# A change to a kernel

A Trainium2 kernel in raw Bass. Each change is traced through the code before it is run; then its result is given, and at the end why.

## The inputs

From the reference program:

~~~python
D_MODEL = 1024
BATCH = 1
SEQ = 512
DEPTH = 2
HEAD_DIM = 64
NSA_HEADS = 8
NSA_KV_GROUPS = 2
NSA_HPG = NSA_HEADS // NSA_KV_GROUPS
NSA_WIDTH = NSA_HEADS * HEAD_DIM
KV_WIDTH = NSA_KV_GROUPS * HEAD_DIM
CMP_BLOCK = 32
CMP_STRIDE = 16
CMP_HIDDEN = 128
SEL_BLOCK = 64
SEL_TOPK = 16
WINDOW = 512
Q_BLOCK = 128
GM_GROUPS = 8
GM_CHUNK = 128
GM_WIDTH = GM_GROUPS * HEAD_DIM
N_BRANCH = 2
D_FF = 2816
ROPE_THETA = 10000.0
EPS = 1e-6
NEG = -1e30
FORCE = 1e4
IN_SIZES = [NSA_WIDTH, 6 * KV_WIDTH, 3 * NSA_HEADS, 2 * GM_WIDTH, D_MODEL, D_MODEL]
IN_WIDTH = sum(IN_SIZES)
IN_SPLITS = np.cumsum(IN_SIZES)[:-1].tolist()
GRID_W = 64
CTX_LEN = 256
N_MIXERS = 2
N_POOL_GROUPS = 4
POOL_WINDOWS = (2, 4, 8, 16)
POOL_GROUP_DIM = D_MODEL // N_POOL_GROUPS
HEAD_DIM_2 = 128
N_Q_HEADS = D_MODEL // HEAD_DIM_2
N_KV_HEADS = 2
Q_PER_KV = N_Q_HEADS // N_KV_HEADS
QKV_DIM = (N_Q_HEADS + 2 * N_KV_HEADS) * HEAD_DIM_2
D_FF_2 = 4 * D_MODEL
N_MOD = 6
N_POOL_LAYERS = (DEPTH + 1) // 2
def setup_inputs(seed=0):
    out = dict(first_inputs(seed))
    for name, value in second_inputs(seed + 1).items():
        if name != "x":
            out[name + "_2"] = value
    return out
def setup_inputs(seed=0):
    import zlib
    import numpy as np
    out = dict(_drawn_inputs(seed))
    spreads = {}
    factors = {'cmp_pe': 7.724,
     'gm_ln_g': 4.613,
     'gm_ln_b': 4.607,
     'gm_bs': 3.21,
     'b_ada_2': 2.676,
     'g_mix_pre_2': 3.464,
     'g_mix_post_2': 2.702,
     'g_mlp_post_2': 2.881,
     'g_q_2': 8.0,
     'g_k_2': 8.0}
    for name, (base, spread) in spreads.items():
        noise = np.random.default_rng([zlib.crc32(name.encode()), seed]).standard_normal(out[name].shape)
        drawn = base * np.exp(spread * noise) if base else spread * noise
        out[name] = __import__('jax').numpy.asarray(drawn.astype(out[name].dtype))
    for name, factor in factors.items():
        out[name] = (out[name] * factor).astype(out[name].dtype)
    return out
~~~

## The kernel

This version passes the check below. Parts that the changes do not touch are left out, as marked.

~~~python
from contextlib import ExitStack
import numpy as np
import concourse.bass as bass
from concourse import mybir
F32 = mybir.dt.float32
F32R = mybir.dt.float32r
BF16 = mybir.dt.bfloat16
ALU = mybir.AluOpType
ACT = mybir.ActivationFunctionType
AX = mybir.AxisListType.X
D = 1024
KT = 8
# ... lines 13 to 15 left out
NF = 22
NF2 = 32
EPS = 1e-6
NR, NW, NA, NE = 2, 4, 2, 15
# ... lines 20 to 26 left out
def ffn_chunks(nf):
    out, at = [], 0
    while at < nf:
        out.append((at, min(4, nf - at)))
        at += 4
    return out
def plan():
    out = []
    def cols(a, idx, r0, nk, c0, n, w):
        for c in range(c0, c0 + n, w):
            out.append((a, idx, r0, nk, c, min(w, c0 + n - c)))
    def ffn1(l, j):
        cs = ffn_chunks(NF)
        for i, (f0, nf) in enumerate(cs):
            for p in range(0, nf, 2):
                out.append(("ffn_w_in", (l, j), 0, KT, (f0 + p) * 128, 256))
                out.append(("ffn_w_in", (l, j), 0, KT, (NF + f0 + p) * 128, 256))
            for g0, ng in ([cs[i - 1]] if i else []) + ([(f0, nf)] if i == len(cs) - 1 else []):
                cols("ffn_w_out", (l, j), g0 * 128, ng, 0, D, 2048 // ng)
    def ffn2(l, halves):
        cs = ffn_chunks(NF2)
        for i, (f0, nf) in enumerate(cs):
            cols("w_mlp_in_2", (l,), 0, KT, f0 * 128, nf * 128, 256)
            if i == len(cs) - 1 and halves:
                for c0 in (0, 512):
                    for g0, ng in cs[-2:]:
                        out.append(("w_mlp_out_2", (l,), g0 * 128, ng, c0, 512))
# ... lines 54 to 56 left out
    for l in range(2):
# ... lines 58 to 60 left out
        out.append(("mix_w_in", (l,), 0, KT, 1280, 128))
        cols("mix_w_in", (l,), 0, KT, 0, 512, 256)
        cols("mix_w_in", (l,), 0, KT, 1304, 1024, 256)
        for m in range(4):
            out.append(("mix_w_in", (l,), 0, KT, 2328 + 256 * m, 256))
            out.append(("proj_a", (l,), 0, 4, 256 * m, 256))
            out.append(("mix_w_in", (l,), 0, KT, 3352 + 256 * m, 256))
            out.append(("proj_b", (l,), 0, 4, 256 * m, 256))
# ... lines 69 to 71 left out
    def among(start, places):
        for g in (3, 2, 1, 0):
            out.insert(start + places[g], ("w_pool_2", (0,), 256 * g, 2, 0, 256))
    among(ffn_start, POOL_CONTEXT)
    SHARED[0] = ffn_start = len(out)
    ffn2(0, False)
    among(ffn_start, [n + 1 for n in POOLED_STEPS])
    SHARED[1] = len(out)
    ffn2(0, True)
    for n in range(2):
        out.insert(SHARED[1] + KEYS_STEP + 1 + 2 * n, ("w_qkv_2", (0,), 0, KT, 1024 + 256 * n, 256))
    cols("w_qkv_2", (0,), 0, KT, 1024, 256, 256)
    cols("w_qkv_2", (0,), 0, KT, 0, 1024, 256)
    cols("w_qkv_2", (0,), 0, KT, 1280, 256, 256)
    cols("w_o_2", (0,), 0, KT, 0, D, 256)
# ... lines 87 to 92 stand in the diff
        more = 2 if a[:3] == "ffn" and k % 3 == 0 and idx != (1, 1) else 1
        if a[:5] == "w_mlp" and k % 2 == 0:
            more = 2
        if a == "ffn_w_out" and r0 >= 16 * 128 and idx != (1, 1):
            more = 0
        if a == "ffn_w_in" and (c0 == NF * 128 or idx == (1, 1) and c0 % (NF * 128) == 0):
            more = 0
        if a == "mix_w_in" and c0 <= 1280 or a == "w_out" and c0 >= 512:
            more = 0
        if SHARED[0] <= k < SHARED[1] or a == "w_qkv_2":
            more = 0
        if done == 8 * 18 and waited < 2:
            more, waited = 0, waited + 1
        elif done < 8 * 18:
            more = min(more, 8 * 18 - done)
        done = min(total, done + more)
        out.append(done)
# ... lines 110 to 123 left out
def behind_attention(slots):
    out = {}
    for l in range(2):
        k = [s[:2] + (s[4],) for s in slots].index(("mix_w_in", (l,), 256))
        for i in range(NR):
            out[k + NW + i] = l
    return out
class Sem:
    def __init__(self, handle):
        self.handle, self.n, self.at, self.fresh = handle, 0, {}, set()
    def up(self, *event, by=1):
        assert event not in self.fresh, event
        self.fresh.add(event)
        self.n += by
        self.at[event] = self.n
        return self.handle, by
    def landed(self, *event):
        return self.up(*event, by=16)
# ... lines 142 to 144 left out
    def to(self, *event):
        if COUNTING[0]:
            return self.handle, self.at.get(event, 1)
        return self.handle, self.at[event]
# ... lines 149 to 152 left out
    def wait_ge(self, handle, value):
        if value > self.seen.get(id(handle), 0):
            self.seen[id(handle)] = value
            self.q.wait_ge(handle, value)
class Tally:
    def then_inc(self, *_):
        return self
# ... lines 160 to 168 left out
def weave(main, side, pace):
    n, live = 0, [True, True]
    while live[0] or live[1]:
# ... lines 172 to 178 left out
        n += 1
def memory(nc, ctx):
    _, nv = vec_layout()
    names = [0]
    def sb(scope, name, shape, dt=F32, side="left"):
        names[0] += 1
        return scope.enter_context(nc.sbuf_tensor(f"{name}_{names[0]}", shape, dt, side=side))
    M = Space()
    M.h = sb(ctx, "h", [128, KT, S])
    sb(ctx, "pad", [128, 8], side="right")
    lat, con, key = Space(), Space(), Space()
    M.lat, M.con, M.key = lat, con, key
    nn = ExitStack()
    lat.nH = sb(nn, "nH", [128, KT, S], F32R, side="right")
    lat.nL = sb(nn, "nL", [128, KT, S], F32R, side="right")
# ... lines 194 to 200 stand in the diff
    M.der = sb(ctx, "der", [128, 192])
    M.ident = sb(ctx, "ident", [128, 128])
    M.ones = sb(ctx, "ones", [128, 128])
    M.epsc = sb(ctx, "epsc", [128, 16])
    lat.scr = [sb(ctx, f"scr{i}", [128, S]) for i in range(4)]
    M.dummy = sb(ctx, "dummy", [128, 16])
    M.negm = sb(ctx, "negm", [128, 128], BF16)
    M.idb = sb(ctx, "idb", [128, 128], BF16)
    M.cneg = sb(ctx, "cneg", [128, 128], BF16)
    M.rowok = sb(ctx, "rowok", [128, 8])
    M.half = sb(ctx, "half", [128, 8])
    M.ctab = sb(ctx, "ctab", [128, 2, 32])
    M.edge = sb(ctx, "edge", [128, 4, 16])
    M.msk = sb(ctx, "msk", [128, 128])
    lat.rs = sb(ctx, "rs", [128, 16])
    M.banks = [ctx.enter_context(nc.psum_tensor(f"ps{i}", [128, 512], F32)) for i in range(8)]
    with ExitStack() as early:
        M.rows = [sb(early, f"row{j}", [128, 1024], side="right") for j in range(NE)]
    with ExitStack() as ph:
        M.hH = sb(ph, "hH", [128, 2, 4, S], F32R, side="right")
        M.hL = sb(ph, "hL", [128, 2, 4, S], F32R, side="right")
    with ExitStack() as ph:
        M.yaH = sb(ph, "yaH", [128, 4, S], F32R)
        M.yaL = sb(ph, "yaL", [128, 4, S], F32R)
        with ExitStack() as at:
# ... lines 226 to 241 left out
            M.PT = [[sb(at, f"PT{i}", [128, 4, S]) for i in range(2)],
                    [M.raw[i][:, :].rearrange("p (a b) -> p a b", a=4) for i in range(2)]]
# ... lines 244 to 246 left out
        M.ybH = sb(ph, "ybH", [128, 4, S], F32R)
        M.ybL = sb(ph, "ybL", [128, 4, S], F32R)
# ... lines 249 to 255 left out
        M.mH = sb(ph, "mH", [128, 8, S], F32R)
        M.mL = sb(ph, "mL", [128, 8, S], F32R)
    cx = ExitStack()
    M.xc = sb(cx, "xc", [128, KT, C])
    with ExitStack() as bc:
# ... lines 261 to 267 left out
        M.hHc = sb(bc, "hHc", [128, 2, 4, C], F32R)
        M.hLc = sb(bc, "hLc", [128, 2, 4, C], F32R)
        M.mid = [sb(bc, f"mid{i}", [128, 2 * C]) for i in range(4)]
        M.fin = [sb(bc, f"fin{i}", [128, S]) for i in range(2)] + [M.cB[1][:, i * S:i * S + S] for i in range(2)]
        with ExitStack() as sc:
# ... lines 273 to 275 left out
            M.sp = [sb(sc, f"s{i}", [128, S + 16], side="right") for i in range(2)]
    sb(nn, "nH2", [128, KT, S], F32R, side="right")
    sb(nn, "nL2", [128, KT, S], F32R, side="right")
    with ExitStack() as ph:
        M.ma = sb(ph, "ma", [128, KT, S])
        with ExitStack() as sc:
            M.hH2 = sb(sc, "hH2", [128, 2, 4, S], F32R)
            M.hL2 = sb(sc, "hL2", [128, 2, 4, S], F32R)
            key.small = sb(sc, "smallk", [128, 16])
            with ExitStack() as one:
                M.mac = sb(one, "mac", [128, KT, C])
            with ExitStack() as one:
                key.nH = sb(one, "nHk", [128, KT, C], F32R)
    kv = ExitStack()
    M.Vtk = sb(kv, "Vtk", [128, 6, 256], side="right")
    cx.close()
    with ExitStack() as ph:
        key.nL = sb(ph, "nLk", [128, KT, C], F32R)
    with ExitStack() as ph:
        key.sdg, key.vT = ([sb(ph, f"{n}k{i}", [128, C]) for i in range(2)] for n in ("sdg", "vT"))
    key.scr = [M.cB[1][:, i * C:i * C + C] for i in range(4)]
    key.qx, key.ssq = key.scr[1:3], (key.scr[0], key.scr[3])
    key.rs = key.small
    key.srs = key.small[:, :].rearrange("p (a b) -> p a b", a=2)
    with ExitStack() as ph:
        M.Q = sb(ph, "Q", [128, 8, S])
# ... lines 302 to 308 left out
        M.Pb = [sb(ph, f"Pb{i}", [128, T]) for i in range(4)]
        M.PTb = sb(ph, "PTb", [128, 3, 3, S])
        M.st2 = sb(ph, "st2", [128, 4, 8])
        M.rq = sb(ph, "rq", [128, 8, 8])
    kv.close()
    nn.close()
    lat.N, con.N, key.N = S, C, C
    lat.half = []
    for x in range(2):
        half = Space()
        half.N, half.cols, half.stat = S // 2, slice(x * S // 2, (x + 1) * S // 2), M.banks[6 + x]
        half.nH, half.nL, half.scr, half.rs, half.r0 = lat.nH, lat.nL, lat.scr, lat.rs, 8 * x
        lat.half.append(half)
    return M
def build(nc, A, out):
    ctx = ExitStack()
    slots, adas = plan(), ada_plan()
    VEC, NV = vec_layout()
    with ctx:
        M = memory(nc, ctx)
        lat, con, key = M.lat, M.con, M.key
        sems = {}
        def sem(name):
            sems[name] = Sem(ctx.enter_context(nc.semaphore(name)))
            return sems[name]
        ld_vec, ld_id, ld_h, ld_xc = sem("ld_vec"), sem("ld_id"), sem("ld_h"), sem("ld_xc")
# ... lines 335 to 341 stand in the diff
        ld_wT, ld_bsb, ld_tab2 = sem("ld_wT"), sem("ld_bsb"), sem("ld_tab2")
        ld_ln = [sem(f"ld_ln{i}") for i in range(2)]
        st_out = [sem(f"st_out{i}") for i in range(8)]
        mm = sem("mm")
        a_cB, a_whi, a_sq, a_rt = sem("a_cB"), sem("a_whi"), sem("a_sq"), sem("a_rt")
        a_xhi, a_fn, a_hhi, a_ev = sem("a_xhi"), sem("a_fn"), sem("a_hhi"), sem("a_ev")
        a_rot, a_exp, a_yhi, a_gt = sem("a_rot"), sem("a_exp"), sem("a_yhi"), sem("a_gt")
        v_one, v_wlo, v_row, v_mod, v_gain = sem("v_one"), sem("v_wlo"), sem("v_row"), sem("v_mod"), sem("v_gain")
        v_ssum, v_rcp, v_dg, v_xr, v_xlo = sem("v_ssum"), sem("v_rcp"), sem("v_dg"), sem("v_xr"), sem("v_xlo")
        v_pr, v_hlo, v_h, v_rope, v_ylo = sem("v_pr"), sem("v_hlo"), sem("v_h"), sem("v_rope"), sem("v_ylo")
        v_st, v_ev, v_ln, v_mg, v_zero = sem("v_st"), sem("v_ev"), sem("v_ln"), sem("v_mg"), sem("v_zero")
        v_hn, v_pl = sem("v_hn"), sem("v_pl")
        p_aff, p_ks, p_scl, p_wT = sem("p_aff"), sem("p_ks"), sem("p_scl"), sem("p_wT")
        p_pl, p_tab = sem("p_pl"), sem("p_tab")
        banks = M.banks
# ... lines 357 to 367 left out
        def take(*group):
            b = now.order.pop(0)
            now.order.append(b)
            bank_of[group] = b
            before = now.holder.get(b)
            now.holder[b] = group
            if before is None:
# ... lines 375 to 377 left out
            return banks[b], emptied_by[before].to(*before)
        def set_aside(*group):
            now.order.remove(bank_of[group])
        def put_back(*group):
            now.order.append(bank_of[group])
# ... lines 383 to 400 left out
        for b_, l_, m_, a1, a2 in adas:
            for q_ in range(2 if a2 else 1):
                mod_col[(b_, l_, m_, q_)] = c_
                c_ += 8
        def mod(b_, l_, m_, q=0):
            m = mod_col[(b_, l_, m_, q)]
            return M.mods[:, m:m + 8]
        der_col = {}
        def der(*name):
            c = der_col.setdefault(name, 8 * len(der_col))
            return M.der[:, c:c + 8]
        offs, at = [], 0
        for s in slots:
            offs.append(at)
            at += 128 * s[3] * s[5]
        def size(k):
# ... lines 417 to 422 stand in the diff
            now.pe += 1
            pe.wait_ge(*a_whi.to(k))
            pe.wait_ge(*v_wlo.to(k))
            return k
# ... lines 427 to 446 stand in the diff
            return row_plan[k]
        def row_tile(j):
            return M.rows[j] if j < NE else M.araw[j % NA]
        def ld_of(j):
            return ld_row[j].to(j) if j < NE else ld_araw[j % NA].to(j)
        def cond_of(j, q):
            if q == 1:
                return "ctx"
            return "c" if j < 8 * 18 else "c2"
        def rows_act(act, upto):
            for j in range(now.rows["act"], upto):
                if j == 26:
                    act.wait_ge(*ld_cB[1].to("ctx"))
                    act.q.activation(M.cB[1][:, :], M.cB[1][:, :], ACT.Silu).then_inc(*a_cB.up("ctx"))
                if j == 8 * 18:
# ... lines 462 to 465 left out
        def rows_dve(dve, upto):
            for j in range(now.rows["dve"], upto):
                b_, l_, m_, a1, a2 = adas[j // 8]
# ... lines 469 to 471 left out
                for q in kinds:
# ... lines 473 to 476 left out
                    if q == kinds[-1]:
                        if a2:
                            dve.wait_ge(*v_row.to(j, "half", 1))
                        dve.q.scalar_tensor_tensor(
                            out=w[:, :], in0=w[:, :], scalar=1.0, in1=M.cB[q][:, :], op0=ALU.mult, op1=ALU.mult,
                            accum_out=total).then_inc(*v_row.up(j))
                        dve.wait_ge(*v_row.to(j))
                    else:
                        if halved[0] is not None:
                            dve.wait_ge(*v_row.to(*halved[0]))
                        for x in range(2):
                            cut = slice(512 * x, 512 * x + 512)
                            dve.q.scalar_tensor_tensor(
                                out=banks[6 + x][:, :], in0=w[:, cut], scalar=1.0, in1=M.cB[q][:, cut], op0=ALU.mult,
                                op1=ALU.mult, accum_out=M.half[:, x:x + 1]).then_inc(*v_row.up(j, "half", x))
                        dve.wait_ge(*v_row.to(j, "half", 1))
                        dve.q.tensor_tensor(total, M.half[:, 0:1], M.half[:, 1:2], ALU.add).then_inc(*v_row.up(j, 0))
                        halved[0] = (j, 0)
                    if f == 7:
                        bias = V("ada_b", l_ * 72 + m_ * 8) if b_ == 1 else V("b_ada_2", l_ * 48 + m_ * 8)
                        dve.wait_ge(*(v_row.to(j) if q == kinds[-1] else v_row.to(j, 0)))
# ... lines 498 to 500 left out
        def products(pe, k, c, nk, to, xs, ready, group, waits):
            hi, lo = view(M.WH, k), view(M.WL, k)
# ... lines 503 to 514 left out
        def slot_pair(pe, want, N, xs, ready, names):
            k = slot_pe(pe, want)
            for c, name in enumerate(names):
                b, free = take(*name)
                products(pe, k, c, slots[k][3], b[:, 0:N], xs, ready, name, free)
# ... lines 520 to 604 left out
        def norm_act(act, g, p, x, came, busy, shift, ahead=None):
            yield from sums_act(act, g, p, x, came, busy, D)
            if ahead is not None:
                ahead()
# ... lines 609 to 754 left out
        def both_halves_act(act, g, shift, came, ahead):
# ... lines 756 to 763 left out
            for i in range(8):
# ... lines 765 to 770 left out
                split_act(act, ahead(i))
# ... lines 772 to 776 left out
        def both_halves_dve(dve, g, update, gain, ahead):
# ... lines 778 to 786 left out
            for i in range(8):
# ... lines 788 to 795 left out
                split_dve(dve, ahead(i - 1))
# ... lines 797 to 822 left out
        def wide_halves_pe(pe, want, n, g, names):
            ks = [slot_pe(pe, want) for _ in range(n)]
            per = slots[ks[0]][5] // 128
            to = []
            for name in names:
                b, free = take(*name)
                pe.wait_ge(*free)
                to.append(b)
            nk = slots[ks[0]][3]
            for x, p in enumerate(lat.half):
                h = g + "AB"[x]
                for i in range(nk):
# ... lines 835 to 837 left out
                    for j, name in enumerate(names):
                        hi, lo = view(M.WH, ks[j // per]), view(M.WL, ks[j // per])
# ... lines 840 to 852 left out
        def step_act(act, n=1):
            k = now.act
            now.act += n
            split_act(act, k + NW)
            rows_act(act, rows_after(k + n - 1))
        def step_dve(dve, n=1):
            k = now.dve
            now.dve += n
            split_dve(dve, k + NW)
            rows_dve(dve, rows_after(k + n - 1))
        def wide_pe(pe, want, n, N, xs, ready, names):
            ks = [slot_pe(pe, want) for _ in range(n)]
            per = slots[ks[0]][5] // 128
            to = []
            for name in names:
                b, free = take(*name)
                pe.wait_ge(*free)
                to.append(b[:, 0:N])
            nk = slots[ks[0]][3]
            for i in range(nk):
# ... lines 873 to 876 left out
                for j, name in enumerate(names):
                    hi, lo = view(M.WH, ks[j // per]), view(M.WL, ks[j // per])
# ... lines 879 to 886 left out
        def ffn_pe(pe, g, p, src, nf, gated, w_in, w_out, hH, hL, halves=False, open_end=False, lead=0):
            N = p.N
            xs, ready = both_x(src) if halves else normed_x(p, src)
            chunks = ffn_chunks(nf)
            def second(ci):
                o = 0
                while o < 8:
                    n = slots[now.pe][5] // 128
# ... lines 895 to 899 left out
            for ci, (f0, cn) in enumerate(chunks):
                for f in range(0, cn, 2):
# ... lines 902 to 904 left out
                    if ci == 0 and f == 0 and halves:
                        wide_halves_pe(pe, w_in, 2, src, a + b)
# ... lines 907 to 918 left out
        def ffn_act(act, g, p, nf, gated, hH, open_end=False, lead=0):
# ... lines 920 to 929 left out
            def high(ci, f):
# ... lines 931 to 933 left out
                act.q.activation(hH[:, ci % 2, f, :], p.scr[(2 if gated else 0) + f % 2][:, 0:N],
                                 ACT.Copy if gated else ACT.Square).then_inc(*a_hhi.up(g, ci, f))
# ... lines 936 to 1042 left out
        def network_end_pe(g):
            k0, last = now.pe, last_chunk(NF)
            now.pe += 3
            def group(pe, x, o):
# ... lines 1047 to 1049 left out
                parts = [(k0 + o // 4, o % 4, last - 1, f) for f in range(4)] + [(k0 + 2, o, last, f) for f in range(2)]
                for n, (k, cb, ci, f) in enumerate(parts):
                    pe.wait_ge(*a_whi.to(k))
                    pe.wait_ge(*v_wlo.to(k))
                    pe.wait_ge(*a_hhi.to(g, ci, f))
                    pe.wait_ge(*v_hlo.to(g, ci, f))
                    hi, lo = view(M.WH, k)[:, f, 128 * cb:128 * cb + 128], view(M.WL, k)[:, f, 128 * cb:128 * cb + 128]
# ... lines 1057 to 1067 left out
        def output_end_pe(g):
            k0 = now.pe
            now.pe += 4
            def group(pe, x, o):
# ... lines 1072 to 1077 left out
                pe.wait_ge(*a_whi.to(k))
                pe.wait_ge(*v_wlo.to(k))
# ... lines 1080 to 1083 left out
            def four(pe):
                c, to = lat.half[0].cols, []
                for o in range(4):
                    b, free = take(g, "O", 0, o)
                    pe.wait_ge(*free)
                    to.append(b[:, 0:S // 2])
                for part in (range(6), range(6, 8)):
                    for o in range(4):
                        k = k0 + o // 2
                        pe.wait_ge(*a_whi.to(k))
                        pe.wait_ge(*v_wlo.to(k))
                        hi, lo, cc = view(M.WH, k), view(M.WL, k), slice(o % 2 * 128, o % 2 * 128 + 128)
# ... lines 1096 to 1113 left out
        def enter_act(act, l, j):
# ... lines 1115 to 1117 left out
            split_act(act, k0 + NW)
            rows_act(act, rows_after(k0))
            both_halves_act(act, g, mod(1, l, 3 * j), lambda x, i: v_h.to(prev, "O", x, i),
                            output_ahead(k0) if j == 2 else network_ahead(k0))
        def enter_dve(dve, l, j):
# ... lines 1123 to 1125 left out
            split_dve(dve, k0 + NW)
            rows_dve(dve, rows_after(k0))
# ... lines 1128 to 1179 left out
        for ft_, br_, qt_ in PAIRS:
            pair_of.append(tuple(len(UNITS) + x_ for x_ in range(2 if br_ else 1)))
# ... lines 1182 to 1187 left out
        def rope_act(act, g, b, N, rot, free):
# ... lines 1189 to 1191 left out
            for x in range(4):
                d0, s0 = 32 * x, 32 * (x ^ 1)
                t = act.q.activation(rot[d0:d0 + 32, 0:N], b[s0:s0 + 32, 0:N], ACT.Copy)
# ... lines 1195 to 1344 left out
        def copy_act(act, g, dst, src, wait):
# ... lines 1346 to 1348 left out
            act.q.activation(dst, src, ACT.Copy).then_inc(*empties(a_ev, *g))
        def attention1_act(act, g, l):
# ... lines 1351 to 1366 left out
            before = (g, "kv", 2, 0, "sum")
            def queries_act(i):
                nonlocal before
                for j in range(2):
                    rope_act(act, (g, "q", 2 * i + j), bank(g, "q", 2 * i + j), S, rot, [v_rope.to(*before)])
                    before = (g, "q", 2 * i + j, "sum")
# ... lines 1373 to 1388 left out
            before = (g, "kc", "sum")
# ... lines 1390 to 1394 left out
            act.wait_ge(*v_rope.to(*before))
# ... lines 1396 to 1419 left out
        def out1_act(act, g, n):
# ... lines 1421 to 1427 left out
            act.q.activation(y[:, :], banks[6 + ft % 2][:, :], ACT.Copy).then_inc(*a_ev.up(g, "y", ft))
            act.wait_ge(*a_ev.to(g, "y", ft))
            act.q.activation(M.yaH[:, ft, :], y[:, :], ACT.Copy).then_inc(*a_yhi.up(g, ft))
        def attention1_dve(dve, g, l):
            tmp, rot = lat.scr[0], lat.scr[1]
            def blocks(j):
# ... lines 1434 to 1436 left out
                for hf in range(2):
                    for x in range(2):
                        src = M.cm[j][64 * x:64 * x + 64, :].rearrange("p (n l) -> p l n", l=16)[:, :, hf:hf + 31]
# ... lines 1440 to 1445 left out
            def key(i):
# ... lines 1447 to 1499 left out
            for k in (now.split["dve"] - 2, now.split["dve"] - 1):
                dve.wait_ge(*a_whi.to(k))
                dve.wait_ge(*v_wlo.to(k))
# ... lines 1503 to 1515 left out
        def top1_dve(dve, g, u):
            hh, br, qt = UNITS[u]
            dve.wait_ge(*mm.to(g, "s", u))
            if br:
                d = place_of[UNITS[u]]
                i = d % NP
                if d >= NP:
                    dve.wait_ge(*mm.to(g, "t", UNITS.index(DENSE[d - NP])))
# ... lines 1524 to 1574 left out
        def attention1_pool(pool, g, l):
            for i in (1, 2):
# ... lines 1577 to 1580 left out
                if i == 1:
                    pool.wait_ge(*mm.to(g, "hc", 0))
                    pool.q.dma_start(M.cw[:, :, :], A["cw"][l, 1]).then_inc(*ld_cw.landed(l, 1))
# ... lines 1584 to 1631 left out
        def gmlp_act(act, g):
# ... lines 1633 to 1645 left out
            for f in range(4):
                act.wait_ge(*v_ev.to(g, "uv", f))
                act.q.activation(M.ybH[:, f, :], M.vf[:, f, :], ACT.Copy).then_inc(*a_yhi.up(g, "yb", f))
# ... lines 1649 to 1688 left out
        def gmlp_pool(pool, g, l):
            pool.wait_ge(*mm.to(g, "v", 3, 0))
            pool.q.dma_start(M.wT[:, :, :], A["wsT"][l]).then_inc(*ld_wT.landed(l))
            pool.q.dma_start(M.bsb[:, :, :], A["bsb"][l]).then_inc(*ld_bsb.landed(l))
            for i in range(2):
                pool.wait_ge(*v_ylo.to(g, 2 + i))
                pool.q.dma_start(lat.scr[2 + i][:, :], A["lnp"][l][:, i, :]).then_inc(*ld_ln[i].landed(l))
# ... lines 1696 to 1700 left out
        def merged_act(act, g):
            before = [(), ()]
            for m in range(4):
                for which in range(2):
                    last = m == 3 and which
# ... lines 1706 to 1709 left out
                    for f in (2 * m, 2 * m + 1):
                        sg = lat.scr[3 * (f % 2)]
                        act.wait_ge(*mm.to(g, "z", which, f))
                        if before[f % 2]:
                            act.wait_ge(*v_mg.to(*before[f % 2]))
# ... lines 1715 to 1717 left out
                    for f in (2 * m, 2 * m + 1) if which else ():
                        act.wait_ge(*v_mg.to(g, "sum", f))
                        act.q.activation(M.mH[:, f, :], lat.scr[1 + f % 2][:, :], ACT.Copy).then_inc(*a_hhi.up(g, "m", f))
                    if last:
                        step_act(act)
        def merged_dve(dve, g):
            for m in range(4):
                for which in range(2):
                    last, k0 = m == 3 and which, now.dve + 1
# ... lines 1727 to 1770 left out
        def mixer_pool(pool, l):
            g = f"mix{l}"
            def tables_in():
                pool.wait_ge(*mm.to(f"ffn{l}0", "O", 1, 7))
                pool.q.dma_start(M.tab[:, :, :], A["rope1"][:, 2:4, :]).then_inc(*ld_tab.landed(l))
                pool.q.dma_start(M.cw[:, :, :], A["cw"][l, 0]).then_inc(*ld_cw.landed(l, 0))
                pool.q.dma_start(M.pe[:, :, :], A["pe"][l]).then_inc(*ld_pe.landed(l))
                pool.q.dma_start(M.w2[:, :], A["w2"][l]).then_inc(*ld_w2.landed(l))
# ... lines 1779 to 1817 left out
        def pool_sums_pool(pool, g, f, hp, sp, N, state):
            src, lo, hi = hp[:, f, :], 0, N + 16
            grp = f // 2
            pool.wait_ge(*a_xhi.to(g, f))
            for lev in range(grp + 1):
# ... lines 1823 to 1832 left out
                src = d
# ... lines 1834 to 1855 left out
        def pool_high_act(act, g, f, gH, y):
# ... lines 1857 to 1859 left out
            act.q.activation(gH[:, f % 4, :], y, ACT.Copy).then_inc(*a_yhi.up(g, f))
# ... lines 1861 to 1927 left out
        def into_ma(p, ma):
            def sink_of(g):
                def sink(dve, ci, o):
                    src = bank(g, "o", ci, o)[:, 0:p.N]
                    dve.wait_ge(*mm.to(g, "o", ci, o))
                    if ci == 0:
                        dve.q.tensor_copy(ma[:, o, :], src).then_inc(*empties(v_h, g, "o", 0, o))
                    else:
                        dve.wait_ge(*v_h.to(g, "o", ci - 1, o))
                        dve.q.tensor_tensor(ma[:, o, :], ma[:, o, :], src, ALU.add).then_inc(*empties(v_h, g, "o", ci, o))
# ... lines 1938 to 1943 left out
        def second_end_pe(g):
            k0, last = now.pe, last_chunk(NF2)
            now.pe += 4
            def parts(pe, x, o, which, to):
                c, cb = lat.half[x].cols, slice(o % 4 * 128, o % 4 * 128 + 128)
                for n in which:
                    k, ci = k0 + o // 4 * 2 + n, last - 1 + n
                    pe.wait_ge(*a_whi.to(k))
                    pe.wait_ge(*v_wlo.to(k))
# ... lines 1953 to 2003 left out
        def after_turn_pe(pe, want, post, g, names, last={}):
# ... lines 2005 to 2007 left out
            def blocks(x, n, hooks):
                h, c = g + "AB"[x], lat.half[x].cols
                for k in n:
                    pe.wait_ge(*a_whi.to(k0 + k))
                    pe.wait_ge(*v_wlo.to(k0 + k))
# ... lines 2013 to 2306 left out
        def context_pool(pool):
            pool.wait_ge(*mm.to("mix1", "O", 1, 7))
            pool.q.dma_start(M.xc[:, :, :], A["ctxT"]).then_inc(*ld_xc.landed())
# ... lines 2310 to 2331 left out
        def latents_pe(pe):
            for s in range(LATENTS_STEPS):
# ... lines 2334 to 2350 left out
                if s in POOLED_STEPS:
                    pool_out_pe(pe, POOL2, POOLED_STEPS.index(s), M.gH, M.gL, S)
# ... lines 2353 to 2364 left out
        def latents_act(act):
# ... lines 2366 to 2377 left out
            for s in range(LATENTS_STEPS):
# ... lines 2379 to 2389 left out
                if s == 6:
                    act.wait_ge(*mm.to(FIN, "rstd"))
                    act.q.activation(M.fin[0][:, :], bank(FIN, "rstd")[:, :], ACT.Copy).then_inc(*empties(a_ev, FIN, "rstd"))
# ... lines 2393 to 2401 left out
                if s - 1 in POOLED_STEPS:
                    pool_out_act(act, POOL2, POOLED_STEPS.index(s - 1), M.hp, S)
# ... lines 2404 to 2418 left out
        def latents_dve(dve):
# ... lines 2420 to 2433 left out
            for s in range(LATENTS_STEPS):
# ... lines 2435 to 2461 left out
                if 8 <= s < 16:
# ... lines 2463 to 2469 left out
                    pool_mean_dve(dve, POOL2, f, M.hp, M.sp, lat.scr[f % 2][:, :], S,
# ... lines 2471 to 2519 left out
        def latents_pool(pool):
            pooled_pool(pool, POOL2, M.hp, M.sp, S)
            drain(norm_pool(pool, MLP2, lat, mod(2, 0, 3)))
        def head_pe(pe, p, name):
            nt = p.N // 128
            u = HEADS.index(name) % 2
# ... lines 2526 to 2531 left out
        def head_spread_pe(pe, p, name):
            u = HEADS.index(name) % 2
# ... lines 2534 to 2538 left out
        def head_in_act(act, p, name, gain, raw_of):
            n, N = HEADS.index(name), p.N
# ... lines 2541 to 2543 left out
            act.q.activation(p.qx[u][:, 0:N], b[:, 0:N], ACT.Copy, scale=gain).then_inc(*a_ev.up(name, "x"))
            act.q.activation(p.ssq[u][:, 0:N], b[:, 0:N], ACT.Square).then_inc(*empties(a_sq, *raw_of))
            a_sq.again(name)
        def head_root_act(act, p, name):
            u, nt = HEADS.index(name) % 2, p.N // 128
# ... lines 2549 to 2551 left out
        def rise_act(act, name):
            n = HEADS.index(name) - 2
            u = n % 2
            act.wait_ge(*mm.to(name, "raw"))
            if n >= 2:
                act.wait_ge(*mm.to(HEADS[n], "sum"))
            act.q.activation(lat.ssq[u][:, :], bank(name, "raw")[:, :], ACT.Square).then_inc(*a_sq.up(name))
        def rise_pe(pe, name):
            n = HEADS.index(name) - 2
# ... lines 2561 to 2567 left out
        def root_act(act, name):
            n, k = HEADS.index(name) - 2, name[0] == "k"
# ... lines 2570 to 2575 left out
        def turn_head_act(act, name):
            n = HEADS.index(name) - 2
# ... lines 2578 to 2580 left out
            for x in range(4):
                d0, s0 = 32 * x, 32 * (x ^ 1)
                t = act.q.activation(M.rot2[n % 2][d0:d0 + 32, :], bank(name, "raw")[s0:s0 + 32, :], ACT.Copy)
            t.then_inc(*empties(a_rot, name, "raw"))
        def cosines_dve(dve, name):
            n = HEADS.index(name) - 2
# ... lines 2587 to 2590 left out
            dve.q.tensor_tensor(M.tmp2[n % 2][:, :], bank(name, "raw")[:, :], M.tg[:, 0 if n > 1 else 2, :], ALU.mult
                                ).then_inc(*v_hn.up(name, "cos"))
        def turn_head_dve(dve, name, dst):
            n, k = HEADS.index(name) - 2, name[0] == "k"
            tmp, rot = M.tmp2[n % 2][:, :], M.rot2[n % 2][:, :]
            dve.wait_ge(*a_rot.to(name, "raw"))
# ... lines 2597 to 2613 left out
        def head_root_dve(dve, p, name):
            u, nt = HEADS.index(name) % 2, p.N // 128
# ... lines 2616 to 2622 left out
        def head_out_dve(dve, p, name, dst):
            u, N = HEADS.index(name) % 2, p.N
# ... lines 2625 to 2647 left out
        def key_dst(p, i):
            return M.cB[i][:, 0:C] if p is key else M.cB[i][:, C:T]
        def tail_pe(pe):
            g, p = "ctxkey", key
# ... lines 2652 to 2654 left out
            slot_pair(pe, "w_qkv_2", C, xs, ready, [("kc0", "raw"), ("kc1", "raw")])
# ... lines 2656 to 2667 left out
        def tail_act(act):
            g, p = "ctxkey", key
            for j in range(4):
                act.wait_ge(*mm.to("ctxmlp", "acc", j))
                act.q.activation(M.mac[:, 2 * j:2 * j + 2, :], bank("ctxmlp", "acc", j)[:, :].rearrange("p (a b) -> p a b", a=2),
                                 ACT.Copy).then_inc(*empties(a_ev, "ctxmlp", "acc", j))
# ... lines 2674 to 2678 left out
            for name in ("kc0", "kc1"):
                head_in_act(act, p, name, V("g_k_2", 0, 1), (name, "raw"))
# ... lines 2681 to 2686 left out
        def tail_dve(dve):
            g, p = "ctxkey", key
# ... lines 2689 to 2703 left out
            dve.wait_ge(*v_row.to(8 * len(adas) - 1))
# ... lines 2705 to 2710 left out
        def latents_on_act(act):
            for n, name in enumerate(("g_q_2", "g_k_2")):
                for x in range(4):
                    d0, s0 = 32 * x, 32 * (x ^ 1)
                    t = act.q.activation(M.epsc[d0:d0 + 32, 8 + n:9 + n], V(name, 0, 1)[s0:s0 + 32, :], ACT.Copy)
# ... lines 2716 to 2720 left out
        def latents_on_pool(pool):
            def tables():
                pool.wait_ge(*mm.to("latmlp0", "O", 1, 7))
                pool.q.dma_start(M.tab2[:, :, :], A["rope2"]).then_inc(*ld_tab2.landed())
# ... lines 2725 to 2730 left out
        def attention2_pe(pe):
            xs, ready = both_x("latatt")
            early = [name for names in BATCHES[0:3] for name in names]
            def rise(*names):
                if names[0] == "kl0":
                    take("hsum")
                    for group in [("hsum",)] + [(name, "raw") for name in early]:
# ... lines 2738 to 2740 left out
            def back(*names):
                for name in names:
                    put_back(name, "raw")
# ... lines 2744 to 2750 left out
            after_turn_pe(pe, "w_qkv_2", "latmlp0post", "latatt", [(name, "raw") for name in early], {5: lambda: rise("kl0", "kl1")})
# ... lines 2752 to 2754 left out
            block(k, 0, "q4", "raw")
# ... lines 2756 to 2758 left out
            block(k, 1, "q5", "raw")
# ... lines 2760 to 2763 left out
            block(k, 0, "q6", "raw")
            rise("q2", "q3")
            block(k, 1, "q7", "raw")
# ... lines 2767 to 2826 left out
        def attention2_act(act):
            k0 = now.act
            now.act += 6
            split_act(act, k0 + NW)
# ... lines 2831 to 2862 left out
        def out2_act(act, u):
# ... lines 2864 to 2870 left out
            act.q.activation(y[:, :], banks[6 + hh % 2][:, :], ACT.Copy).then_inc(*a_ev.up("y2", hh))
            act.wait_ge(*a_ev.to("y2", hh))
            act.q.activation(lat.nH[:, hh, :], y[:, :], ACT.Copy).then_inc(*a_yhi.up("y2", hh))
        def attention2_dve(dve):
            k0 = now.dve
            now.dve += 6
            split_dve(dve, k0 + NW)
# ... lines 2878 to 2939 left out
        def merge_end_pe():
            k0 = now.pe
            now.pe += 4
            def part(pe, x, o, tiles, to):
                k, c, cc = k0 + o // 2, lat.half[x].cols, slice(o % 2 * 128, o % 2 * 128 + 128)
                pe.wait_ge(*a_whi.to(k))
                pe.wait_ge(*v_wlo.to(k))
                hi, lo = view(M.WH, k), view(M.WL, k)
# ... lines 2948 to 2958 left out
            def begun(pe, o):
                for i in (o, o + 1):
# ... lines 2961 to 2963 left out
                    to.append(b[:, 0:S // 2])
# ... lines 2965 to 2982 left out
        def rest_act(act):
            k0 = now.act
            now.act += 4
            split_act(act, k0 + NW)
            def into(act, x, o):
                act.wait_ge(*mm.to("wo", "O", x, o))
                act.q.activation(M.ma[:, o, lat.half[x].cols], bank("wo", "O", x, o)[:, 0:S // 2], ACT.Copy
# ... lines 2990 to 2992 left out
        def rest_dve(dve):
            k0 = now.dve
            now.dve += 4
            split_dve(dve, k0 + NW)
# ... lines 2997 to 3050 left out
            attention2_dve(dve)
            rest_dve(dve)
        def pool_program(pool):
            pool.wait_ge(*ld_vec.to())
            for l in range(2):
                network_pool(pool, l, 0)
                mixer_pool(pool, l)
                network_pool(pool, l, 1)
            context_pool(pool)
            latents_pool(pool)
            drain(norm_pool(pool, "ctxkey", key, mod(2, 1, 0, 1)))
            latents_on_pool(pool)
            attention2_pool(pool)
            rest_pool(pool)
        late = behind_attention(slots)
# ... lines 3066 to 3083 stand in the diff
            sp.q.dma_start(M.ident[:, :], A["ident"]).then_inc(*ld_id.landed())
            sp.q.dma_start(M.h[:, :, :], A["xT"]).then_inc(*ld_h.landed())
            sp.q.dma_start(M.cB[0][:, :], A["cb"]).then_inc(*ld_cB[0].landed("c"))
            for j in range(16):
                row(j)
            for k in range(NR):
                raw(k)
            sp.q.dma_start(M.negm[:, :], A["negm"]).then_inc(*ld_negm.landed())
            sp.q.dma_start(M.idb[:, :], A["idb"]).then_inc(*ld_idb.landed())
            sp.q.dma_start(M.cneg[:, :], A["cneg"]).then_inc(*ld_cneg.landed())
            sp.q.dma_start(M.rowok[:, 0:4], A["rowok"]).then_inc(*ld_rowok.landed())
            sp.q.dma_start(M.ctab[:, :, :], A["crope"]).then_inc(*ld_ctab.landed())
            sp.q.dma_start(M.msk[:, :], A["msk"]).then_inc(*ld_msk.landed())
            sp.q.dma_start(M.edge[:, :, :], A["edge"]).then_inc(*ld_edge.landed())
            for k in range(NR, NR + NW - 1):
                raw(k)
            loaded, changed = 16, False
            for k in range(len(slots)):
                if loaded == 8 * 18 + 1 and k and row_plan[k - 1] == 8 * 18 and not changed:
                    changed = True
                    sp.wait_ge(*v_row.to(8 * 18 - 1))
# ... lines 3105 to 3111 stand in the diff
                for i in range(8):
                    sp.wait_ge(*v_h.to("latmlp1post" + "AB"[x], i))
                    sp.q.dma_start(out[:, i, p.cols], M.h[:, i, p.cols]).then_inc(*st_out[i].landed(x))
            for i in range(8):
                sp.wait_ge(*st_out[i].to(1))
        COUNTING[0] = True
        begin()
        for program in (pe_program, act_program, dve_program, pool_program, sp_program):
            program(Lane(Tally()))
        assert now.pe == now.act == now.dve == len(slots), (now.pe, now.act, now.dve, len(slots))
        COUNTING[0] = False
        begin()
        block = ctx.enter_context(nc.Block())
        block.tensor(lambda g: pe_program(Lane(g)))
        block.scalar(lambda g: act_program(Lane(g)))
        block.vector(lambda g: dve_program(Lane(g)))
# ... lines 3128 to 3170 left out
def kernel(**inputs):
# ... lines 3172 to 3189 left out
    for a, idx, r0, nk, c0, n in plan():
# ... lines 3191 to 3194 left out
        parts.append(b.reshape(-1))
    arrays["wst"] = np.concatenate(parts)
    parts = []
    for b_, l, m, _, _ in ada_plan():
        w = I["ada_w" if b_ == 1 else "w_ada_2"][l][:, m * 1024:(m + 1) * 1024]
        parts.append(w.T.reshape(8, 128, 1024))
# ... lines 3201 to 3224 left out
~~~

## The check

Each version is built for the chip and then run in the instruction-level simulator with its race detector on. The run must end, and the outputs must be finite and agree with the reference within bounds. A version can fail by a data race, a semaphore race, a deadlock, NaN or inf, wrong values, a read of memory that it has not written, or a refusal by the build. The simulator fills memory that was never written with NaN and refuses most reads of bytes that still belong to an earlier tile. The race detector takes semaphore waits and drains, with what follows from them, as order. Queue order serves between TensorE's matmuls and transposes, except in the row-tile case below; on another engine it does not order a compute instruction's write after an earlier compute instruction's read, whatever the distance. It also counts as data races, when nothing orders them, two engines on one PSUM bank and 32-partition quadrant, reads included; two matmuls from different row tiles of one tiling mode into one bank and quadrant; and two Pool instructions in which different Q7 cores both read or both write the same 16 partitions, the cores being counted from each operand's start partition. A wait on an engine's compute instruction covers its earlier compute instructions. Most reads of SBUF or PSUM bytes last written under another tensor's name are refused, padding included.

## Change 1, to the kernel above

~~~diff
--- before.py
+++ after.py
@@ -87,6 +87,14 @@
     ffn2(1, True)
     return out
 SHARED = [0, 0]
+def raw_buffers(slots):
+    last, use, before = [-1] * (NR + 1), [], []
+    for k in range(len(slots)):
+        b = min(range(NR + 1 if SHARED[0] + 5 <= k < SHARED[1] - 4 else NR), key=lambda x: last[x])
+        use.append(b)
+        before.append(last[b])
+        last[b] = k
+    return use, before, use.index(NR), last[NR]
 def row_steps(slots, total):
     done, out, waited = 16, [], 0
     for k, (a, idx, r0, nk, c0, n) in enumerate(slots):
@@ -194,7 +202,8 @@
     M.raw = [sb(ctx, f"raw{i}", [128, 2048]) for i in range(NR)]
     M.WH = [sb(ctx, f"WH{i}", [128, 2048], F32R) for i in range(NW)]
     M.WL = [sb(ctx, f"WL{i}", [128, 2048], F32R) for i in range(NW)]
-    M.araw = [sb(ctx, f"araw{i}", [128, 1024]) for i in range(NA)]
+    M.raw.append(sb(ctx, "araw", [128, 1024 * NA]))
+    M.araw = [M.raw[NR][:, 1024 * i:1024 * i + 1024] for i in range(NA)]
     M.cB = [sb(ctx, f"cB{i}", [128, 1024]) for i in range(2)]
     M.vec = sb(ctx, "vec", [128, (nv + 15) // 16 * 16])
     M.mods = sb(ctx, "mods", [128, 38 * 8])
@@ -335,7 +344,7 @@
         ld_cB = [sem(f"ld_cB{i}") for i in range(2)]
         ld_row = [sem(f"ld_row{i}") for i in range(NE)]
         ld_araw = [sem(f"ld_araw{i}") for i in range(NA)]
-        ld_raw = [sem(f"ld_raw{i}") for i in range(NR)]
+        ld_raw = [sem(f"ld_raw{i}") for i in range(NR + 1)]
         ld_negm, ld_idb, ld_cneg, ld_rowok = sem("ld_negm"), sem("ld_idb"), sem("ld_cneg"), sem("ld_rowok")
         ld_ctab, ld_msk, ld_edge = sem("ld_ctab"), sem("ld_msk"), sem("ld_edge")
         ld_tab, ld_cw, ld_pe, ld_w2 = sem("ld_tab"), sem("ld_cw"), sem("ld_pe"), sem("ld_w2")
@@ -417,6 +426,7 @@
             return slots[k][3] * slots[k][5]
         def view(t, k):
             return t[k % NW][:, 0:size(k)].rearrange("p (k c) -> p k c", k=slots[k][3])
+        raw_use, raw_before, first_third, last_third = raw_buffers(slots)
         def slot_pe(pe, want):
             k = now.pe
             assert slots[k][0] == want, (slots[k], want)
@@ -427,20 +437,20 @@
         def split_act(act, upto):
             for k in range(now.split["act"], min(upto, len(slots))):
                 n = size(k)
-                act.wait_ge(*ld_raw[k % NR].to(k))
+                act.wait_ge(*ld_raw[raw_use[k]].to(k))
                 if k >= NW:
                     act.wait_ge(*mm.to("slot", k - NW))
-                act.q.activation(M.WH[k % NW][:, 0:n], M.raw[k % NR][:, 0:n], ACT.Copy).then_inc(*a_whi.up(k))
+                act.q.activation(M.WH[k % NW][:, 0:n], M.raw[raw_use[k]][:, 0:n], ACT.Copy).then_inc(*a_whi.up(k))
                 now.split["act"] = k + 1
         def split_dve(dve, upto):
             for k in range(now.split["dve"], min(upto, len(slots))):
                 n = size(k)
                 now.split["dve"] = k + 1
-                dve.wait_ge(*ld_raw[k % NR].to(k))
+                dve.wait_ge(*ld_raw[raw_use[k]].to(k))
                 if k >= NW:
                     dve.wait_ge(*mm.to("slot", k - NW))
                 dve.wait_ge(*a_whi.to(k))
-                dve.q.tensor_tensor(M.WL[k % NW][:, 0:n], M.raw[k % NR][:, 0:n], M.WH[k % NW][:, 0:n].bitcast(F32),
+                dve.q.tensor_tensor(M.WL[k % NW][:, 0:n], M.raw[raw_use[k]][:, 0:n], M.WH[k % NW][:, 0:n].bitcast(F32),
                                     ALU.subtract).then_inc(*v_wlo.up(k))
         row_plan = row_steps(slots, 8 * len(adas))
         def rows_after(k):
@@ -3066,18 +3076,24 @@
         def sp_program(sp):
             def raw(k):
                 n = size(k)
-                if k >= NR:
-                    sp.wait_ge(*a_whi.to(k - NR))
-                    sp.wait_ge(*v_wlo.to(k - NR))
+                if raw_before[k] >= 0:
+                    sp.wait_ge(*a_whi.to(raw_before[k]))
+                    sp.wait_ge(*v_wlo.to(raw_before[k]))
+                if k == first_third:
+                    sp.wait_ge(*v_row.to(row_plan[k] - 1))
                 if k in late:
                     sp.wait_ge(*mm.to(f"mix{late[k]}", "v", 3, 2))
                 src = A["wst"][offs[k]:offs[k] + 128 * n].rearrange("(p n) -> p n", p=128)
-                sp.q.dma_start(M.raw[k % NR][:, 0:n], src).then_inc(*ld_raw[k % NR].landed(k))
+                b = raw_use[k]
+                sp.q.dma_start(M.raw[b][:, 0:n], src).then_inc(*ld_raw[b].landed(k))
             def row(j):
                 if j == 26:
                     sp.q.dma_start(M.cB[1][:, :], A["cbc"]).then_inc(*ld_cB[1].landed("ctx"))
                 if j >= NE + NA:
                     sp.wait_ge(*v_row.to(j - NA))
+                if j in (row_plan[first_third], row_plan[first_third] + 1):
+                    sp.wait_ge(*a_whi.to(last_third))
+                    sp.wait_ge(*v_wlo.to(last_third))
                 ld = ld_row[j] if j < NE else ld_araw[j % NA]
                 sp.q.dma_start(row_tile(j)[:, :], A["ast"][j]).then_inc(*ld.landed(j))
             sp.q.dma_start(M.vec[:, 0:NV], A["vec"]).then_inc(*ld_vec.landed())
@@ -3105,7 +3121,8 @@
                     sp.q.dma_start(M.cB[0][:, :], A["cb2"]).then_inc(*ld_cB[0].landed("c2"))
                 if k + NR + NW - 1 < len(slots):
                     raw(k + NR + NW - 1)
-                while loaded < min(rows_after(k) + NA - 1, 8 * len(adas)):
+                ahead = 0 if row_plan[k] == row_plan[first_third] and k < last_third - 3 else NA - 1
+                while loaded < min(rows_after(k) + ahead, 8 * len(adas)):
                     row(loaded)
                     loaded += 1
             for x, p in enumerate(lat.half):
~~~

### Trace

1. Hunks in the diff's order.
   - `raw_buffers` assigns each weight slot a raw buffer: two in general, three for `SHARED[0] + 5 <= k < SHARED[1] - 4`.
   - `memory`: the two `araw` tensors of 1024 fp32 columns become one of 2048, appended as `M.raw[2]`; `M.araw` becomes two slices of it.
   - `ld_raw` grows to three semaphores.
   - `split_act` and `split_dve` index `M.raw` and `ld_raw` through `raw_use[k]`.
   - `raw(k)` waits on `raw_before[k]`, and for `first_third` also on `v_row`.
   - `row(j)` for the first two rows after the borrowed span waits on `last_third`.
   - The SP loop holds back row prefetch through `ahead`.

2. Buffer assignment, first trips. All `last` are -1, so k=0 takes 0 and k=1 takes 1. At k=2, `last` is 0 and 1, so buffer 0 is taken, with before 0. This equals `k % NR` with wait k-2 until the span. `SHARED` is set by `plan()`, and `slots, adas = plan(), ada_plan()` runs before `raw_buffers(slots)`, so the values are present.

3. The span. Write S0 for `SHARED[0]`. `ffn2(0, False)` has 8 chunks with two `w_mlp_in_2` slots each. The second-matmul slots are partly unprinted; 16 of 512 columns fit the pattern. Four `w_pool_2` slots are inserted before `SHARED[1] = len(out)`. That gives about 36 slots, so the span is S0+5 to S0+31. At S0+5 buffer 2 has `last` -1 and wins, so `first_third` = S0+5. S0+6 and S0+7 take the buffers of S0+3 and S0+4, S0+8 takes buffer 2 again, and so on every third slot. On this count `last_third` is S0+29. At S0+32 only buffers 0 and 1 remain, and the older was used at S0+30, so `raw_before` is 30. No buffer is reused without naming its previous slot.

4. Do the bytes keep a legal owner? Row DMAs and slot DMAs both go through the one handle `araw`, so a read never meets another tensor's name. A slot fills at most 8 × 256 = 2048 columns, the whole tensor. The split reads `[:, 0:n]`, exactly what the DMA of that slot wrote. The total is unchanged: 2 × 4 KiB becomes 8 KiB per partition, allocated at the same place in the sequence. `row_tile(j)[:, :]` slices a slice, a form that `key.scr` built from `M.cB[1][:, ...]` also goes through. `M.PT` takes `M.raw[i]` for `range(2)`, so the third entry is not reached.

5. Entry into the third buffer. Are row reads finished before raw(S0+5) overwrites them? Let R be `row_plan[S0+5]`. Since `if SHARED[0] <= k < SHARED[1]` gives `more = 0`, the plan is flat from S0-1 to the end of the shared part, and R rows are planned by S0-1. The wait is `v_row.to(R - 1)`. That event is the increment on the in-place `scalar_tensor_tensor` with `out=w[:, :]`, the last printed touch of the row. A wait on a DVE instruction covers earlier ones, so row R-2 in the other half is covered too. The row DMAs are covered, since DVE takes each row after it has landed (the wait itself is in lines left out).

6. Could row R or R+1 already be in flight by then? At a slot with `row_plan[k]` at most R-1, `loaded` reaches at most R, so indices stay below R. At any slot with `row_plan[k] == R` before `last_third - 3`, `ahead` is 0 and `loaded` stops at R. The flat stretch ahead of S0 is included, because the test is on the value and not on the span. No such row precedes raw(S0+5).

7. Does holding back rows break the `c2` load, which needs `loaded == 8 * 18 + 1` while `row_plan[k - 1] == 8 * 18`? That could matter only if R were 144. Counting rates: 16 to start, roughly 39 for each of the first FFNs and about 22 for the first mixer gives about 116 before the FFN of layer 1, index 0. That FFN reaches 144, two slots are skipped, and the layer 1 mixer adds over 20 more. R is therefore well above 144, and there `ahead` is still 1, so 145 is reached as before.

8. Can SP's wait for row R-1 block what DVE needs in order to reach it? SP sits at iteration S0 issuing raw(S0+5). Slots up to S0+4 were issued earlier and row R-1 was loaded at iteration S0-1 or before. `step_dve` at slot S0-1 splits below S0+3, then runs the rows; even if the rows came only at the step for S0, the split bound is S0+4. Neither needs slot S0+5. The layout of the steps at the end of the layer 1 FFN is partly unprinted, but a split of S0+5 needs `mm.to("slot", S0+1)`, inside the shared part. No cycle appears.

9. Leaving the third buffer. At iteration k = S0+26, raw(S0+31) is issued first, waiting on slot S0+28. Then `ahead` is 1 and row R is issued after `a_whi.to(last_third)` and `v_wlo.to(last_third)`. Slot S0+29 is split at the step starting at S0+26, bound S0+30. Its raw data was issued at iteration S0+24 and it needs `mm` of S0+25. Nothing held behind row R is needed for that. Grouped steps only shift the point: all slots through S0+31 are issued already. Row R+1 carries the same waits. Both readers of the full 2048 columns, the ACT copy and the DVE subtract, are thus complete before either half is overwritten.

10. Rows after the span. `row_plan` grows again from `SHARED[1]`, and `loaded` is back at R+1 by then, the same lead as before. `row(j)` still waits on `v_row.to(j - NA)`. If R were already the total, the added row test would never fire, which is harmless.

11. Semaphores. `ld_raw[2]` receives 16 for each slot of that buffer, and the next DMA on it waits for both splits of the previous one, so two DMAs never share it in flight. The Trainium skill warns, in DMA: Bandwidth & Descriptors, that two DMAs in flight on one semaphore make a wait pass early; the `raw_before` waits prevent that. `ld_araw` is separate. One more semaphore stays clearly inside the 256 of the core.

12. The `late` waits. `behind_attention` names slots k+4 and k+5 in layers 0 and 1, before S0, where assignment equals `k % NR`; both buffers lent to `M.PT` are guarded as before. After the span the parity of buffers 0 and 1 may flip, but every printed access goes through `raw_use`. Any use of `M.raw` or `M.araw` in omitted lines cannot be judged.

13. Weighing. No printed line opens an unordered access, a wait cycle or an unwritten read. The riskiest new access is the raw(S0+5) DMA across both row halves, closed by `sp.wait_ge(*v_row.to(row_plan[k] - 1))` together with `ahead = 0`; the return is closed by the waits on `last_third`. The remaining doubt is a deadlock through unprinted step order near S0. The forecast is that the version passes.

Verdict before the run: it passes the check (chance of passing: 86 in 100).

### Result

The version passed the check. It also gave the right result on a Trainium2 chip.

## Why change 1 passed

A near version deadlocked:

~~~text
DeadlockException: Deadlock detected!
simulate(): machine quiescent with 40 timeline(s) still parked — deadlock:
  core 0 I-12933: parked on SemWait { wait: SyncWait { sync_type: semaphore, id: 173, ant_name: Some("v_pr"), wait_mode: sem_ge_imm, wait_value: Some(95), wait_reg: None }, receive_overhead_ns: 29 }
  core 0 I-22719: parked on SemWait { wait: SyncWait { sync_type: semaphore, id: 173, ant_name: Some("v_pr"), wait_mode: sem_ge_imm, wait_value: Some(95), wait_reg: None }, receive_overhead_ns: 8 }
~~~

From that version to this one:

~~~diff
--- before.py
+++ after.py
@@ -91,5 +91,5 @@
     last, use, before = [-1] * (NR + 1), [], []
     for k in range(len(slots)):
-        b = min(range(NR + 1 if SHARED[0] <= k < SHARED[1] - 4 else NR), key=lambda x: last[x])
+        b = min(range(NR + 1 if SHARED[0] + 5 <= k < SHARED[1] - 4 else NR), key=lambda x: last[x])
         use.append(b)
         before.append(last[b])
~~~

The easiest place to break is SP waiting for a row that SP itself has yet to load. `raw(first_third)` waits on `sp.wait_ge(*v_row.to(row_plan[k] - 1))`, and the loop issues `raw(k + NR + NW - 1)`, five slots ahead, before the rows of the same iteration.

Write S0 for `SHARED[0]` and R for `row_plan[first_third]`. Because `more = 0` from S0 on, `row_plan[S0 - 1]` is already R. With `SHARED[0] + 5`, the wait comes in iteration S0. Iteration S0-1 has then loaded every row below R, so row R-1 is on its way and DVE can increment `v_row`.

In the near version `first_third` is S0 and the wait comes in iteration S0-5. By then rows are loaded only to `row_plan[S0 - 6]` plus `NA - 1` = 1. If slots S0-5 to S0-1 add two or more rows, as the printed rates suggest, row R-1 is unissued and SP blocks on its own later DMA.

The message prints only waits on `v_pr` at 95, which are likely downstream; it does not show SP's wait. The rule comes from the code: one queue's program order. The differing line is the only edit.

The trace in hindsight. The forecast was right. Step 8 decided it: SP waits in iteration S0 while "row R-1 was loaded at iteration S0-1 or before", which is exactly what the near version lacks. Step 5's flat plan from S0-1 supports it. The recounts hold: 36 shared slots, buffer 2 used from S0+5 to S0+29, row R released at S0+26. Steps 3, 7 and 8 rested partly on left-out lines (the second-matmul slots, the row rates, the step order near S0). The pass settles the deadlock doubt of step 13 and the unseen uses of `M.raw` and `M.araw` raised in step 12, for the check; the chip run gave the right result too.

To carry over. When a prefetching queue gains a wait on work that depends on its own loads, convert the slot to the iteration that issues it and check that those loads are issued before the wait in the queue's program order.
